# A change to a kernel

A Trainium2 kernel in raw Bass. Each change is traced through the code before it is run; then its result is given, and at the end why.

## The inputs

From the reference program:

~~~python
D_MODEL = 1024
BATCH = 1
SEQ = 256
DEPTH = 2
N_A_LAYERS = DEPTH // 2
N_B_LAYERS = DEPTH - N_A_LAYERS
D_FF = 2816
CONV_WIDTH = 3
N_HEADS = 16
N_KV_GROUPS = 4
HEADS_PER_GROUP = N_HEADS // N_KV_GROUPS
HEAD_DIM = D_MODEL // N_HEADS
N_BRANCH = 3
CMP_BLOCK = 32
CMP_STRIDE = 16
CMP_HIDDEN = 2 * HEAD_DIM
SLC_BLOCK = 64
N_SELECT = 16
WINDOW = 512
Q_BLOCK = 128
N_BUCKETS = 32
MAX_EXACT = N_BUCKETS // 2
MAX_DISTANCE = 4096
EPS = 1e-6
NEG = -1e30
BIG = 1e30
QBLK = 128
NORM_EPS = 1e-6
ROPE_BASE = 10000.0
MAX_POS_OFFSET = 4096
A_HEADS = 8
A_HEAD_DIM = 64
IDX_HEADS = 4
IDX_DIM = 64
DSA_TOPK = 256
A_WIDTH = A_HEADS * A_HEAD_DIM
B_HEADS = 4
B_QK_DIM = 64
B_V_DIM = 128
RET_CHUNK = 128
B_WIDTH = B_HEADS * B_V_DIM
C_HEADS = 4
C_QK_DIM = 64
C_V_DIM = 128
C_WIDTH = C_HEADS * C_V_DIM
D_HEADS = 8
D_NOPE_DIM = 64
D_ROPE_DIM = 32
D_V_DIM = 64
D_Q_LORA = 256
D_KV_LORA = 128
D_WIDTH = D_HEADS * D_V_DIM
EVEN_MIX_WIDTH = A_WIDTH + B_WIDTH
EVEN_IN = sum(EVEN_WIDTHS)
def setup_inputs(seed=0):
    out = dict(first_inputs(seed))
    for name, value in second_inputs(seed + 1).items():
        if name != "x":
            out[name + "_2"] = value
    return out
def setup_inputs(seed=0):
    import zlib
    import numpy as np
    out = dict(_drawn_inputs(seed))
    spreads = {}
    factors = {'ffn2_norm': 3.116,
     'attn_q_norm': 7.746,
     'kv_norm': 5.181,
     'k_norm': 7.448,
     'cmp_pe_k': 4.583,
     'post_norm_2': 3.446,
     'diff_subln_2': 6.727,
     'mla_q_norm_2': 8.0,
     'mla_kv_norm_2': 8.0}
    for name, (base, spread) in spreads.items():
        noise = np.random.default_rng([zlib.crc32(name.encode()), seed]).standard_normal(out[name].shape)
        drawn = base * np.exp(spread * noise) if base else spread * noise
        out[name] = __import__('jax').numpy.asarray(drawn.astype(out[name].dtype))
    for name, factor in factors.items():
        out[name] = (out[name] * factor).astype(out[name].dtype)
    return out
~~~

## The kernel

This version passes the check below. Parts that the changes do not touch are left out, as marked.

~~~python
from contextlib import ExitStack
import numpy as np
import concourse.bass as bass
from concourse import mybir
F32 = mybir.dt.float32
F32R = mybir.dt.float32r
BF16 = mybir.dt.bfloat16
I32 = mybir.dt.int32
ALU = mybir.AluOpType
ACT = mybir.ActivationFunctionType
AX = mybir.AxisListType.X
P = 128
T = 256
# ... lines 14 to 18 left out
ND = 4
# ... lines 20 to 31 left out
C_ID, C_ONE, C_BLK, C_PB, C_PD, C_M, C_DEC, C_FRB, C_FRD, C_PM = (
# ... lines 33 to 68 left out
        row = 32
# ... lines 70 to 74 left out
class Tiles:
    def __init__(self, base, starts):
        self.base, self.starts = base, starts
    def __getitem__(self, key):
        rows, t, cols = key
        return self.base[rows, self.starts[t]:self.starts[t] + T][:, cols]
def build(nc, a, out):
    ctx = ExitStack()
    with ctx:
        def sb(name, shape, dt=F32):
            return ctx.enter_context(nc.sbuf_tensor(name, shape, dt))
        sems = {}
        def S(name):
            if name not in sems:
                sems[name] = ctx.enter_context(nc.semaphore(name))
            return sems[name]
# ... lines 91 to 95 left out
        sqs = sb("sqs", [P, 512])
# ... lines 97 to 106 left out
        gsub, gmq, gmk, gq, gk = par[:, 112:113], par[:, 113:115], par[:, 115:116], par[:, 116:117], par[:, 117:120]
# ... lines 108 to 118 left out
        rt = sb("rt", [P, 512])
        rstd = sb("rstd", [P, 512])
# ... lines 121 to 141 left out
        psum = ctx.enter_context(nc.psum_tensor("psum", [P, 8 * 512], F32))
        bank = [psum[:, 512 * i:512 * (i + 1)] for i in range(8)]
# ... lines 144 to 151 left out
        ident = cst[:, C_ID:C_ID + P]
        blk1 = cst[:, C_BLK:C_BLK + P]
# ... lines 154 to 161 left out
        qT = arena[:, 20:28]
# ... lines 163 to 263 left out
        row = 0
# ... lines 265 to 426 left out
        JOBS = {
            "kv": [fm(0, raw[:, 0:2]), fm(1, raw[:, 2:4]), fm(2, kT[:, 0:2]), nat(3, 0, T, vn[:, 0]),
                   fm(4, kT[:, 2:4]), nat(5, 0, T, vn[:, 1])],
            "q": [fm(0, qT[:, 0:2]), nat(1, 0, 48, gates[:, :, :], ACT.Sigmoid)]
            + [fm(c + 1, qT[:, 2 * c:2 * c + 2]) for c in range(1, 4)],
            "even": [fm(c, bqk[:, 2 * c:2 * c + 2]) for c in range(2)]
            + [fm(2, iq)]
            + [special(3, [("F", 0, lambda w: w[:, 0:P], P), ("F", T, lambda w: w[:, 64:132], 68)],
                       [(ik[64:P], lambda b: b[64:P, 0:T], slice(64, P)),
                        (ik[0:64], lambda b: b[0:64, T:2 * T], slice(0, 64)),
                        (iwT, lambda b: b[64:68, T:2 * T], slice(64, 68))])]
# ... lines 438 to 444 left out
            + [special(1, [("F", 0, lambda w: w[:, 0:P], P)], [(dq[:, 2], lambda b: b[:, 0:T], slice(0, P))])]
            + [special(1, [("F", 0, lambda w: w[:, 64:160], 96)],
                       [(dkr[64:96, :], lambda b: b[64:96, 0:T], slice(64, 96))])]
# ... lines 448 to 465 left out
        def nsa_duos():
            duos = []
            for pair in range(8):
                g, heads = pair // 2, (2 * pair, 2 * pair + 1)
                rows = [slice(0, 64), slice(64, P)]
                q = [qT[r, pair] for r in rows]
                gate = [gates[:, :, 6 * pair + br:6 * pair + br + 4:3].rearrange("p t h -> p h t") for br in range(3)]
                tile = dict(tile=pair, unit=pair, gate=None)
                duos.append(dict(kind="cmp", q=q, k=[kcT[r, g * NC:(g + 1) * NC] for r in rows],
                                 bias=tcmp[:, :].rearrange("p (i n h) -> p h i n", i=2, h=16)[:, 2 * pair:2 * pair + 2],
                                 scale=SQRT_D, v=[vc[:, g * 64:(g + 1) * 64]] * 2, rows=rows, coef=gate[0],
                                 first=True, last=False, **tile))
                for br in range(2):
                    src = [kT if (g % 2) == half else kS for half in range(2)]
                    duos.append(dict(kind="full", q=q, k=[src[i][rows[i], 2 * br + g // 2] for i in range(2)],
                                     bias=t384[:, pair % 2, :, :], scale=SQRT_D,
                                     v=[[vn[:, br, t, g * 64:(g + 1) * 64] for t in range(2)]] * 2, rows=rows,
                                     coef=gate[1 + br], first=False, last=br == 1, **tile))
            return duos
        def even_duos():
            duos = []
            rows = [slice(0, 64), slice(64, P)]
            for pair in range(4):
                duos.append(dict(kind="full", q=[eq[r, pair] for r in rows], k=[ek[r, pair] for r in rows],
                                 bias=dmask[:, None, :].to_broadcast([P, 2, 384]), scale=SQRT_D,
                                 v=[[ev[:, t, h * 64:(h + 1) * 64] for t in range(2)] for h in (2 * pair, 2 * pair + 1)],
                                 rows=rows, coef=None, first=True, last=True, tile=pair, unit=pair, gate=eg[:, pair]))
            return duos
        def odd_duos():
            duos = []
            bias = causal[:, None, :].to_broadcast([P, 2, 384])
            rows = [slice(0, 64), slice(64, P)]
            for h in range(4):
                v = [cv[:, t, h * P:(h + 1) * P] for t in range(2)]
                duos.append(dict(kind="full", q=[cq[r, h] for r in rows], k=[ck[r, h] for r in rows], bias=bias,
                                 scale=SQRT_D, v=[v, v], rows=[slice(0, P)] * 2, coef="lambda", first=True, last=True,
                                 tile=h, unit=h, gate=None))
            for pair in range(4):
                hs = (2 * pair, 2 * pair + 1)
                duos.append(dict(kind="full", q=[q96[0:96, h] for h in hs], k=[k96[0:96, h] for h in hs], bias=bias,
                                 scale=96 ** -0.5, v=[[mv[:, t, h * 64:(h + 1) * 64] for t in range(2)] for h in hs],
                                 rows=rows, coef=None, first=True, last=True, tile=4 + pair, unit=4 + pair,
                                 gate=dg[:, pair]))
            return duos
        STAGES = {"nsa": nsa_duos(), "even": even_duos(), "odd": odd_duos()}
        DBASE, FBASE, UBASE = {}, {}, {}
        m0 = f0 = u0 = 0
        for name, duos in STAGES.items():
            DBASE[name], FBASE[name], UBASE[name] = m0, f0, u0
# ... lines 515 to 519 left out
        TILE_COUNT = {"nsa": {c: c + 1 for c in range(8)}, "even": {0: 9, 1: 10, 2: 11, 3: 12, 4: 13, 5: 13, 6: 14, 7: 14},
                      "odd": {4: 15, 5: 16, 6: 17, 7: 18, 0: 19, 1: 19, 2: 20, 3: 20}}
        @block.tensor
        def _(pe):
            wb = Ring("b")
            n = dict(half=0, rn=0, sq=0, sqn=0, pj=0, ffn=0, hid=0, sa=0, tok=0, copy=0, res=RES)
            mm = nc.tensor.matmul
            pe.sem_inc(wb.free, 2)
            def sum_squares(nacc, w, mat, src=None, dst=None):
                src = sqs[:, :] if src is None else src
                dst = bank[6] if dst is None else dst
                n["sq"] += 1
                pe.wait_ge(S("sq_ready"), n["sq"])
                if dst is bank[6]:
                    pe.wait_ge(S("rt_ready"), n["rn"])
                for t in range(nacc):
# ... lines 536 to 541 stand in the diff
                for j in range(4):
                    n["half"] += 1
                    pe.wait_ge(S("half_ready"), n["half"])
                    m = mm(bank[6][:, 0:T], one1, sqm[:, 2 * j, :], start=j == 0, stop=j == 3)
                m.then_inc(S("ss_ready"), 1)
                n["rn"] += 1
                n["sqn"] += 4
            def sum_pairs():
                pe.wait_ge(S("rt_ready"), n["rn"])
                for j in range(4):
                    pe.wait_ge(S("sqn_ready"), n["sqn"] + j + 1)
                    for t in (2 * j, 2 * j + 1):
                        m = mm(bank[7][:, T:2 * T], one1, sqm[:, t, :], start=t == 0, stop=t == KT - 1)
                m.then_inc(S("ss_ready"), 1)
                n["rn"] += 1
                n["sqn"] += 4
            def turn_rms():
                n["tok"] += 1
                pe.wait_ge(S("rms_ready"), n["tok"])
                for tt in range(2):
                    m = mm(bank[7][:, T - 2 + tt:T - 1 + tt], rln[:, tt * P:(tt + 1) * P], ident[:, 0:1],
                           start=True, stop=True)
                m.then_inc(S("tok_ready"), 1)
            def first_chunk(dsts, cols):
                for k in range(KT):
                    pe.wait_ge(S("gh_ready"), n["hn"] + k + 1)
                    for i, (dst, c) in enumerate(zip(dsts, cols)):
                        wh, wl = c(k)
                        mm(dst, wh, hnh[:, k, :], start=k == 0 and i == 0, stop=False)
                        mm(dst, wl, hnh[:, k, :], start=False, stop=False)
                for k in range(KT):
                    pe.wait_ge(S("hn_ready"), n["hn"] + k + 1)
                    for i, (dst, c) in enumerate(zip(dsts, cols)):
                        m = mm(dst, c(k)[0], hnl[:, k, :], start=False, stop=k == KT - 1 and i == len(dsts) - 1)
                n["hn"] += KT
                return m
            def mm3(dst, wh, wl, xh, xl, start, stop):
                mm(dst, wh, xh, start=start, stop=False)
                mm(dst, wh, xl, start=False, stop=False)
                return mm(dst, wl, xh, start=False, stop=stop)
            def add_rows(i, u, xh, xl, chunks, tiles=None, first=False):
# ... lines 583 to 586 left out
                for o in range(KT):
                    c = slice(o * P, (o + 1) * P)
# ... lines 589 to 593 left out
            def weights(s, g):
                c = slice(g * P, (g + 1) * P)
# ... lines 596 to 602 left out
            def ffn(sums=True, extra=lambda: None, halves=False):
                def up(i, u):
# ... lines 605 to 614 left out
                    for g in range(2):
                        c = slice(g * P, (g + 1) * P)
# ... lines 617 to 640 left out
            def conv():
                def gates_in(i, u):
# ... lines 643 to 650 left out
                    for g, dst in enumerate((bank[b][:, 0:T], bank[b][:, T:2 * T], bank[b + 1][:, 0:T])):
                        if i is FIRST and u == 0 and g < 2:
                            continue
                        if g == 2 and u == 1:
                            pe.wait_ge(S("rt_ready"), n["rn"])
                        if g != 1:
                            pe.wait_ge(S("a_lo"), n["sa"] + 2 * u + g // 2 + 1 + 4 * i)
                        s, c = (n["sa"] + g // 2) % 2, slice(g % 2 * P, g % 2 * P + P)
# ... lines 659 to 675 left out
            def project(name, between=lambda chunk: None):
                jobs = JOBS[name]
                for idx, job in enumerate(jobs):
# ... lines 679 to 695 left out
                    else:
                        for kind, at, cols, m_ in job["parts"]:
                            for k in range(KT):
# ... lines 699 to 702 left out
                                else:
                                    t = slice(m_ * P, (m_ + 1) * P)
# ... lines 705 to 708 left out
                    if idx == 1:
                        turn_rms()
                    if idx == len(jobs) - 1 or jobs[idx + 1]["chunk"] != chunk:
                        between(chunk)
                n["sa"] += len(COLS[name])
            def mix_out(name):
                pe.wait_ge(S("rt_ready"), n["rn"])
                for i, c in enumerate(OUT_ORDER[name]):
                    if c in TILE_COUNT[name]:
                        pe.wait_ge(S("tile_ready"), TILE_COUNT[name][c])
                    add_rows(i // 2, i % 2, hnh[:, c, :], hnl[:, c, :], KT,
# ... lines 720 to 726 stand in the diff
                    between(st)
                    if st < M:
                        g, du = d0 + st, duos[st]
                        x0 = 2 * (g % 2)
# ... lines 731 to 736 stand in the diff
                            for i in range(2):
                                x = mm(bank[x0 + i][:, T:384], q[i][:, 0:P], k[i][:, 0:P], start=True, stop=True)
                        else:
                            for t in range(2):
                                for i in range(2):
                                    x = mm(bank[x0 + i][:, t * NC:(t + 1) * NC], q[i][:, t * P:(t + 1) * P], k[i],
                                           start=True, stop=True)
                        x.then_inc(S("s_ready"), 1)
                    if st >= LAG and st - LAG < M:
                        j = st - LAG
                        g, du = d0 + j, duos[j]
# ... lines 748 to 753 left out
                        for i in range(1 if merged else 2):
                            p, b = probs(g)[:, i], bank[6 + i]
                            if du["kind"] == "full":
                                pe.transpose(b[:, 0:P], p[:, T:384], ident)
                                pe.transpose(b[:, P:T], p[:, 0:P], ident)
                                x = pe.transpose(b[:, T:384], p[:, P:T], ident)
                            else:
                                pe.transpose(b[0:NC, 0:P], p[:, 0:NC], ident)
                                x = pe.transpose(b[0:NC, P:T], p[:, NC:2 * NC], ident)
                        x.then_inc(S("pt_ready"), 1)
                    if st >= LAG + 1:
# ... lines 765 to 772 left out
                        rows = du["rows"]
                        if du["kind"] == "cmp":
                            for i in range(2):
                                x = mm(o[rows[i], 0:T], v_[i], pt[i][0:NC, 0:T], start=first, stop=last)
                        elif du["coef"] == "lambda":
                            mm(o[:, 0:T], v_[0][0], pt[0][:, 0:T], start=True, stop=False)
                            x = mm(o[:, P:T], v_[0][1], pt[0][:, T:384], start=False, stop=True)
                        else:
                            for i in range(2):
                                mm(o[rows[i], 0:T], v_[i][0], pt[i][:, 0:T], start=first, stop=False)
                            for i in range(2):
                                x = mm(o[rows[i], P:T], v_[i][1], pt[i][:, T:384], start=False, stop=last)
# ... lines 785 to 789 left out
            for j in range(4):
                for t in range(2):
                    for tt in range(2):
                        x = pe.transpose(bank[j][:, t * T + tt * P:t * T + (tt + 1) * P],
                                         xn[:, tt, (2 * j + t) * P:(2 * j + t + 1) * P], ident)
# ... lines 795 to 797 left out
            mm(bank[7][0:16, 0:EW], rb[:, :], onehot[:, 0:EW], start=True, stop=True).then_inc(S("rows_ready"), 1)
            mm(bank[5][0:16, 0:EW], rb[:, :], onehot[:, EW:2 * EW], start=True, stop=True).then_inc(S("rows_ready"), 1)
# ... lines 800 to 818 left out
            def kv_between(c):
                if c in (3, 5):
                    sum_squares(1, 512, blk1)
            project("kv", kv_between)
            pe.wait_ge(S("cmp_w_loaded"), 32)
            for v in range(2):
                pe.wait_ge(S("blk_ready"), 8 * (v + 1))
                if v == 1:
                    pe.wait_ge(S("rt_ready"), n["rn"])
                for j in range(16):
                    x = mm(bank[7 - v][:, 0:60], w1s[v][:, j, :], blk[:, v, j, :], start=j == 0, stop=j == 15)
                x.then_inc(S("cmp_ready"), 1)
            ffn(sums=False)
            pe.wait_ge(S("hcmp_ready"), 2)
            def q_between(c):
                if c == 0:
                    mm(bank[0][:, 0:60], w2k[:, :], hcmp[:, 0, :], start=True, stop=True)
                    for g in range(4):
# ... lines 837 to 842 stand in the diff
            pe.wait_ge(S("nsa_in"), 1)
# ... lines 844 to 855 stand in the diff
                for h in heads:
                    r = slice(64 * (h % 2), 64 * (h % 2) + 64)
                    if h >= 2:
                        pe.wait_ge(S("relu_ready"), h - 1)
                    for tt in range(2):
                        x = mm(bank[h % 2][:, tt * T:(tt + 1) * T], iq[r, h // 2, tt * P:(tt + 1) * P], ik[r, :],
                               start=True, stop=True)
                    x.then_inc(S("idx_ready"), 1)
            def retention_scores(heads):
                for h in heads:
                    r = slice(64 * (h % 2), 64 * (h % 2) + 64)
                    q, k = rot[r, h // 2], rot[r, 2 + h // 2]
# ... lines 868 to 870 left out
                    mm(b[:, 0:T], k[:, 0:P], q, start=True, stop=True)
                    mm(b[:, T:384], k[:, P:T], q[:, P:T], start=True, stop=True).then_inc(S("ret_s"), 1)
            def retention_values(heads):
                for h in heads:
# ... lines 875 to 879 left out
                    mm(o[:, 0:T], bv[:, 0, h * P:(h + 1) * P], p[:, 0:T], start=True, stop=False)
                    mm(o[:, P:T], bv[:, 1, h * P:(h + 1) * P], p[:, T:384], start=False, stop=True
                       ).then_inc(S("ret_o"), 1)
            def even_between(c):
                if c == 2:
                    wait_scaled(pe, PJ["q"] + 2)
                    for j in range(2):
                        x = mm(bank[2 + j][:, :], cst[:, C_PB:C_PB + P],
                               bqk[:, 2 * j:2 * j + 2, :], start=True, stop=True)
                    x.then_inc(S("bswap_ready"), 1)
                elif c == 4:
                    wait_scaled(pe, PJ["q"] + 4)
                    pe.wait_ge(S("rt_ready"), n["rn"])
# ... lines 893 to 902 left out
                elif c == 7:
                    wait_finished(pe, PJ["q"] + 6)
                    pe.wait_ge(S("rt_ready"), n["rn"])
# ... lines 906 to 909 left out
                elif c == 10:
                    pe.wait_ge(S("ret_out"), 4)
                    for j in range(2):
                        x = mm(bank[2 + j][:, :], one1, bqk[:, 2 * j:2 * j + 2, :], start=True, stop=True)
                    x.then_inc(S("gn_sum"), 1)
                elif c in (12, 13):
                    sum_squares(1, 512, one1)
# ... lines 917 to 920 left out
            attend("even")
            mix_out("even")
            sum_residual()
            def odd_between(c):
                if c == 2:
                    sum_squares(2, T, one1)
                elif c == 3:
                    sum_squares(1, T, one1)
                elif c == 4:
                    wait_scaled(pe, PJ["even"] + 3)
                    mm(bank[7][64:96, 0:T], cst[64:96, C_PD + 64:C_PD + 96], dkr[64:96, :], start=True, stop=True
                       ).then_inc(S("dkr_swap"), 1)
                elif c == 5:
                    pe.wait_ge(S("latent_w_loaded"), 32)
                    pe.wait_ge(S("lat_ready"), 1)
                    for h in range(8):
                        for k in range(2):
                            x = mm(bank[h // 2][0:96, h % 2 * T:(h % 2 + 1) * T], uq[:, k, h * 96:(h + 1) * 96],
# ... lines 939 to 941 left out
                elif c == 6:
                    pe.wait_ge(S("rt_ready"), n["rn"])
                    pe.wait_ge(S("dkr_turned"), 1)
                    vcols = ukv.rearrange("p (h c) -> p h c", h=8)[:, :, 64:P]
                    for tt in range(2):
                        x = mm(bank[6 + tt][:, :], dq[:, 2, tt * P:(tt + 1) * P], vcols, start=True, stop=True)
                    x.then_inc(S("mv_mm"), 1)
                elif c == 7:
                    for h in range(8):
                        if h % 2 == 0:
                            pe.wait_ge(S("q96_evac"), h // 2 + 1)
                        x = mm(bank[h // 2][0:64, h % 2 * T:(h % 2 + 1) * T], ukv[:, h * P:h * P + 64],
# ... lines 954 to 956 left out
                elif c == 8:
                    for j in range(4):
                        pe.wait_ge(S("k96_evac"), j + 1)
                        mm(bank[j][0:96, :], cst[0:96, C_PD:C_PD + 96], q96[0:96, 2 * j:2 * j + 2, :],
# ... lines 961 to 963 left out
            def sum_heads(st):
                if st in (9, 10):
                    pe.wait_ge(S("max_ready"), DBASE["odd"] + 7)
# ... lines 967 to 970 left out
            for j in range(4):
                half, tt = j // 2, j % 2
                if Y_BANK[j] == 6:
                    pe.wait_ge(S("rt_ready"), n["rn"])
# ... lines 975 to 987 left out
        def _(act):
# ... lines 989 to 1029 left out
            def squares(srcs, dst=None):
                dst = sqs[:, :] if dst is None else dst
                at = 0
                act.wait_ge(S("ss_ready"), n["rn"])
# ... lines 1034 to 1036 left out
                x.then_inc(S("sq_ready"), 1)
            def take_root(w, inv, dst=None, used=0, src=None):
                dst = rt if dst is None else dst
                src = bank[6] if src is None else src
                act.wait_ge(S("ss_ready"), n["rn"] + 1)
                act.wait_ge(S("rt_used"), n["rn"] - used)
                act.activation(dst[:, 0:w], src[:, 0:w], ACT.Sqrt, bias=eps[:, 0:1], scale=inv
                               ).then_inc(S("rt_ready"), 1)
                n["rn"] += 1
# ... lines 1046 to 1049 left out
            def root_residual(src, wait):
                act.wait_ge(S("ss_ready"), n["rn"])
# ... lines 1052 to 1055 left out
                act.wait_ge(S("ss_ready"), n["rn"] + 1)
                act.wait_ge(S("rt_used"), n["rn"])
                act.activation(rt[:, 0:T], bank[6][:, 0:T], ACT.Sqrt, bias=eps[:, 0:1], scale=1.0 / D
                               ).then_inc(S("rt_ready"), 1)
# ... lines 1060 to 1073 left out
            def deferred_norm(g):
                act.wait_ge(S("ss_ready"), n["rn"])
# ... lines 1076 to 1084 left out
            def root_pairs():
                act.wait_ge(S("ss_ready"), n["rn"] + 1)
                act.wait_ge(S("rt_used"), n["rn"])
                act.activation(rt[:, 0:T], bank[7][:, T:2 * T], ACT.Sqrt, bias=eps[:, 0:1], scale=1.0 / D
                               ).then_inc(S("rt_ready"), 1)
# ... lines 1090 to 1157 left out
            def project(name, between=lambda chunk: None):
                jobs = JOBS[name]
                n["pn"] += 1
                for idx, job in enumerate(jobs):
# ... lines 1162 to 1164 left out
                    if idx == 1:
                        act.wait_ge(S("tok_ready"), n["pn"])
                        link(act.activation(rtok, bank[7][:, T - 2:T], ACT.Copy))
                        act.sem_inc(S("tok_copied"), 1)
# ... lines 1169 to 1195 left out
            def attend(name, behind=lambda st: None):
                duos = STAGES[name]
                M, d0 = len(duos), DBASE[name]
                for st in range(M + LAG + 2):
                    if LAG <= st < M + LAG:
                        g = d0 + st - LAG
                        act.wait_ge(S("pt_ready"), g + 1)
                        if g >= 2:
                            act.wait_ge(S("pv_done"), g - 1)
                        r = slice(2 * (g % 2), 2 * (g % 2) + 2)
                        if duos[st - LAG]["coef"] == "lambda":
                            x = act.activation(ptb[:, 2 * (g % 2), :], bank[6][:, 0:384], ACT.Copy)
                        elif duos[st - LAG]["kind"] == "full":
                            x = act.activation(ptb[:, r, :], two_banks(6, P, 384), ACT.Copy)
                        else:
                            x = act.activation(ptb[0:NC, r, 0:T], two_banks(6, NC, T), ACT.Copy)
                        x.then_inc(S("pt_copied"), 1)
                    if name == "nsa" and st >= LAG + 2 and duos[st - LAG - 2]["last"]:
                        du = duos[st - LAG - 2]
                        act.wait_ge(S("pv_done"), d0 + st - LAG - 1)
                        act.activation(hnh[:, du["tile"], :], bank[4 + du["unit"] % 2][:, 0:T], ACT.Copy
                                       ).then_inc(S("o_hi"), 1)
                    if st < M:
                        g = d0 + st
                        act.wait_ge(S("max_ready"), g + 1)
                        if duos[st]["kind"] == "cmp":
                            p = probs(g)[:, :, 0:2 * NC]
                            x = act.activation(p, p, ACT.Exp)
                        else:
                            for m in range(2):
                                r, p = 2 * (g % ND) + m, probs(g)[:, m]
                                for lo, hi, i in ((0, T, 1), (T, 384, 0)):
                                    x = act.activation(p[:, lo:hi], p[:, lo:hi], ACT.Exp, scale=-1.0,
                                                       bias=nmx[:, r, i:i + 1], accum_out=sm[:, r, i:i + 1])
                        x.then_inc(S("exp_ready"), 1)
                    behind(st)
# ... lines 1232 to 1238 left out
            for half in range(2):
                k = slice(4 * half, 4 * half + 4)
# ... lines 1241 to 1250 left out
            act.sem_inc(S("a_hi"), 1)
# ... lines 1252 to 1255 left out
            act.dma_start(posi[:, :], a["positions_2"].to_broadcast([P, T])).then_inc(S("rest_loaded"), 16)
# ... lines 1257 to 1271 left out
            def kv_between(c):
# ... lines 1273 to 1275 left out
                elif c in (3, 5):
                    take_root(512, 1.0 / 64)
            project("kv", kv_between)
            first_two("ffn")
            act.wait_ge(S("pj_ready"), n["pj"])
            for t in range(KT):
                gained(G_FFN1_1, t)
            for v in range(2):
                act.wait_ge(S("cmp_ready"), v + 1)
                act.activation(hcmp[:, v, :], bank[7 - v][:, 0:60], ACT.Gelu_apprx_tanh).then_inc(S("hcmp_ready"), 1)
            ffn(G_FFN1_1, "q", sums=False)
            deferred_norm(G_MIX_1)
            def q_between(c):
                if c == 0:
                    act.wait_ge(S("kc_ready"), 1)
                    act.activation(vc[:, :], bank[1][0:NC, 0:T], ACT.Copy)
# ... lines 1292 to 1302 stand in the diff
            ffn(G_FFN2_1, "even")
            deferred_norm(G_PRE_0)
            def even_between(c):
                if c == 4:
                    act.wait_ge(S("widx_turned"), 1)
                    act.activation(widx[:, :, :].rearrange("p t h -> p (t h)"), bank[6][:, 0:8], ACT.Copy
                                   ).then_inc(S("widx_ready"), 1)
                if c in (4, 6):
                    for h in (c - 4, c - 3):
                        act.wait_ge(S("idx_ready"), h + 1)
                        if h >= 2:
                            act.wait_ge(S("score_done"), h - 1)
# ... lines 1315 to 1320 left out
                if c in (12, 13):
                    take_root(512, 1.0 / P, (rt, sqs)[c - 12], c - 12)
# ... lines 1323 to 1329 left out
            attend("even")
# ... lines 1331 to 1334 left out
            def odd_between(c):
# ... lines 1336 to 1338 left out
                elif c == 2:
                    take_root(T, 1.0 / 256)
                    squares([(dq[:, 2, :], T)])
                elif c == 3:
                    take_root(T, 1.0 / 128)
# ... lines 1344 to 1362 left out
            def c_norm(st):
                if st in (7, 9):
                    j = (st - 7) // 2
                    act.wait_ge(S("c_out"), j + 1)
                    squares([(cq[:, 2 * j:2 * j + 2, :].rearrange("p t c -> p (t c)"), 512)], (sqs[:, :], rstd[:, :])[j])
                elif st in (10, 11):
                    take_root(512, 1.0 / P, (rt, sqs)[st - 10], st - 10, bank[st - 10])
            attend("odd", c_norm)
# ... lines 1371 to 1378 left out
        def _(v):
            link = Link(v, "dve_link")
            n = dict(rn=0, ffn=0, hid=0, acc=0, sa=0, ra=0, gh=0, sqn=0, pj=0, copy=0)
            v.sem_inc(S("a_free"), 2)
            v.sem_inc(S("hid_ready"), 2)
            v.sem_inc(S("gs_ready"), 2)
            v.sem_inc(S("conv_ready"), 2)
            def inverse_root(w):
                v.wait_ge(S("rt_ready"), n["rn"] + 1)
                link(v.reciprocal(rstd[:, 0:w], rt[:, 0:w]))
                v.sem_inc(S("rt_used"), 1)
                n["rn"] += 1
            def inverse_rms(tokens=False):
                v.wait_ge(S("rt_ready"), n["rn"] + 1)
                link(v.reciprocal(rln, rt[:, 0:T]))
                v.sem_inc(S("rt_used"), 1)
                if tokens:
                    v.sem_inc(S("rms_ready"), 1)
                n["rn"] += 1
            def lo_a(w=T, i=0, u=0):
# ... lines 1399 to 1403 left out
                v.sem_inc(S("a_free"), 1)
# ... lines 1405 to 1446 left out
            def residual(scale, g=None):
# ... lines 1448 to 1454 left out
                v.sem_inc(wb_free, 1)
# ... lines 1456 to 1458 left out
            def post_residual(g, following=None, last=False):
# ... lines 1460 to 1466 left out
                v.sem_inc(wb_free, 1)
# ... lines 1468 to 1485 left out
            def ffn(g, after, sums=True, tasks={}):
# ... lines 1487 to 1489 left out
                def step(i, u, more=True):
                    hs, gs = (n["hid"] + u) % 2, (n["ffn"] + u) % 2
                    v.wait_ge(S("gu_ready"), n["ffn"] + u + 1 + 2 * i)
                    v.tensor_tensor(tmp[:, gs, :].rearrange("p (g c) -> p g c", g=2),
                                    bank[4 + gs][:, :].rearrange("p (g c) -> p g c", g=2),
                                    rln[:, None, :].to_broadcast([P, 2, T]), ALU.mult).then_inc(S("gs_ready"), 1)
# ... lines 1496 to 1526 left out
            def conv(after):
                r2 = rstd[:, 0:T]
                link(v.memset(tmp[:, 0, 0:2], 0.0))
                def first_lows(half):
# ... lines 1531 to 1534 left out
                    if half:
                        x.then_inc(S("a_lo"), 1)
                        v.wait_ge(S("a_lo"), n["sa"] + 1)
                        v.sem_inc(S("a_free"), 1)
# ... lines 1539 to 1563 left out
                def lo_conv(i, u, j):
# ... lines 1565 to 1570 left out
                    v.sem_inc(S("a_free"), 1)
# ... lines 1572 to 1588 left out
            def attend(name, between=lambda st: None, behind=lambda st: None):
# ... lines 1590 to 1592 left out
                for st in range(M + back):
                    between(st)
                    if st < M:
                        g, du = d0 + st, duos[st]
                        x0, r = 2 * (g % 2), slice(2 * (g % ND), 2 * (g % ND) + 2)
                        v.wait_ge(S("s_ready"), g + 1)
# ... lines 1599 to 1618 left out
                    if 1 <= st <= M:
# ... lines 1620 to 1626 left out
                        if du["coef"] is None:
                            v.reciprocal(rs[:, r, :], sm[:, r, :]).then_inc(S("rs_ready"), 1)
# ... lines 1629 to 1652 left out
                    if st >= back and duos[st - back]["last"]:
# ... lines 1654 to 1668 left out
                        if name == "nsa":
                            v.wait_ge(S("o_evac"), u0_ + du["unit"] + 1)
                            v.sem_inc(S("tile_ready"), 1)
# ... lines 1672 to 1674 left out
                        elif tile % 2:
                            v.wait_ge(S("o_evac"), u0_ + du["unit"] + 1)
                            v.sem_inc(S("c_out"), 1)
# ... lines 1678 to 1693 left out
            for half in range(2):
# ... lines 1695 to 1699 left out
                k = slice(4 * half, 4 * half + 4)
# ... lines 1701 to 1704 left out
            v.sem_inc(S("a_lo"), 1)
            v.sem_inc(S("a_free"), 1)
            n["sqn"] += 4
            lo_first("ffn", 1)
            def copy_parameters():
# ... lines 1710 to 1712 left out
                v.sem_inc(S("par_ready"), 1)
            def reduce_angle(ang, col):
# ... lines 1715 to 1722 left out
                v.sem_inc(S("ang_ready"), 1)
# ... lines 1724 to 1741 left out
            def kv_between(c):
                if c in (3, 5):
# ... lines 1744 to 1746 left out
                    link(v.scalar_tensor_tensor(kk, kk, gk[:, 1 + r:2 + r], rstd[:, :], ALU.mult, ALU.mult))
            project("kv", kv_between)
            v.sem_inc(S("kT_ready"), 1)
# ... lines 1750 to 1753 left out
            lo_first("q", 1)
            def normed_queries(j):
                inverse_root(512)
                qq = qT[:, 2 * j:2 * j + 2, :].rearrange("p t c -> p (t c)")
                link(v.scalar_tensor_tensor(qq, qq, gq[:, 0:1], rstd[:, :], ALU.mult, ALU.mult))
            def q_between(c):
                if c == 1:
                    inverse_root(60)
                    link(v.scalar_tensor_tensor(kcT[:, :], kcT[:, :], gk[:, 0:1], rstd[:, 0:60], ALU.mult, ALU.mult))
                elif c in (2, 3):
                    normed_queries(c - 2)
# ... lines 1765 to 1782 stand in the diff
            attend("nsa", late_queries)
            mix_rest("nsa")
            lo_first("ffn", 0)
            residual(1.0, G_FFN2_1)
            lo_first("ffn", 1)
            ffn(G_FFN2_1, "even")
            residual(0.5, G_PRE_0)
            lo_first("even", 1)
            def rotate(i):
                link(v.tensor_tensor(rot[:, i, :], bank[2 + i // 2][:, i % 2 * T:(i % 2 + 1) * T], rope[:, 1, :],
                                     ALU.mult))
                link(v.tensor_tensor(tmp[:, 0, 0:T], bqk[:, i, :], rope[:, 0, :], ALU.mult))
                return link(v.tensor_tensor(rot[:, i, :], rot[:, i, :], tmp[:, 0, 0:T], ALU.add))
            def index_sums(heads):
                for h in heads:
# ... lines 1798 to 1805 left out
                    v.sem_inc(S("score_done"), 1)
# ... lines 1807 to 1812 left out
            def group_root(j):
                v.wait_ge(S("rt_ready"), n["rn"] + 1)
                link(v.reciprocal(rstd[:, 0:512], (rt, sqs)[j][:, 0:512]))
                v.sem_inc(S("rt_used"), 1)
                n["rn"] += 1
            def group_norm(j):
                r2 = bqk[:, 2 * j:2 * j + 2, :].rearrange("p t c -> p (t c)")
                g2 = bg[:, 2 * j:2 * j + 2, :].rearrange("p t c -> p (t c)")
                link(v.tensor_tensor(r2, r2, rstd[:, :], ALU.mult))
# ... lines 1822 to 1836 left out
            def even_between(c):
# ... lines 1838 to 1842 left out
                elif c == 3:
                    rotate(2)
                    rotate(3)
                    v.sem_inc(S("rot_ready"), 1)
# ... lines 1847 to 1859 left out
                elif c == 10:
                    v.wait_ge(S("gn_sum"), 1)
                    for j in range(2):
                        r2 = bqk[:, 2 * j:2 * j + 2, :].rearrange("p t c -> p (t c)")
                        link(v.scalar_tensor_tensor(r2, bank[2 + j][:, :], -1.0 / P, r2, ALU.mult, ALU.add))
                        v.sem_inc(S("gn_centered"), 1)
# ... lines 1866 to 1871 left out
            v.sem_inc(S("dsa_in"), 1)
            attend("even", behind=lambda st: group_root(0) if st == len(STAGES["even"]) else None)
# ... lines 1874 to 1884 left out
            r = slice(64, 96)
# ... lines 1886 to 1893 left out
            def odd_between(c):
                if c == 0:
# ... lines 1896 to 1899 left out
                    v.sem_inc(S("lam_in"), 1)
# ... lines 1901 to 1910 left out
                elif c == 4:
                    v.wait_ge(S("dkr_swap"), 1)
                    link(v.tensor_tensor(tmp[r, 0, 0:T], bank[7][r, 0:T], rope[r, 3, :], ALU.mult))
                    v.sem_inc(S("dkr_turned"), 1)
# ... lines 1915 to 1931 left out
            v.sem_inc(S("odd_in"), 1)
            def c_norm(j):
                v.wait_ge(S("rt_ready"), n["rn"] + (1, 2)[j == 0])
                link(v.reciprocal(rstd[:, 0:512], (rt, sqs)[j][:, 0:512]))
                v.sem_inc(S("rt_used"), 1)
# ... lines 1937 to 1952 left out
        def _(g):
            g.sem_inc(S("b_lo"), 2)
# ... lines 1955 to 1967 left out
            def rows(chunks_):
# ... lines 1969 to 1976 left out
            g.dma_start(lamp[:, :, :], a["diff_lambda_2"].to_broadcast([P, 4, 64])).then_inc(S("lamp_loaded"), 16)
            after_first_a("ffn")
            for c in range(FC):
# ... lines 1980 to 1982 left out
                if c % 2 and c < 16:
                    q = slice(8 * (c - 1), 8 * (c + 1))
                    g.dma_start(fscr[q].rearrange("q h m -> h q m"),
                                frow[0:16, None, 0:BW].to_broadcast([16, 16, BW])).then_inc(S("bias_stored"), 16)
# ... lines 1987 to 2012 left out
            def attend(name):
                for st, du in enumerate(STAGES[name]):
                    g_ = DBASE[name] + st
                    g.wait_ge(S("rs_ready"), g_ + 1)
                    if du["kind"] == "cmp" or du["coef"] == "lambda":
                        continue
                    for i in range(2):
                        r, p = 2 * (g_ % ND) + i, probs(g_)[:, i, 0:T]
                        x = g.tensor_scalar(p, p, rs[:, r, 1:2], None, ALU.mult)
                    x.then_inc(S("p1_scaled"), 1)
# ... lines 2023 to 2056 left out
~~~

## The check

Each version is built for the chip and then run in the instruction-level simulator with its race detector on. The run must end, and the outputs must be finite and agree with the reference within bounds. A version can fail by a data race, a semaphore race, a deadlock, NaN or inf, wrong values, a read of memory that it has not written, or a refusal by the build. The simulator fills memory that was never written with NaN and refuses most reads of bytes that still belong to an earlier tile.

## Change 1, to the kernel above

~~~diff
--- before.py
+++ after.py
@@ -536,6 +536,22 @@
                     m = mm(dst[:, 0:w], mat, src[:, t * w:(t + 1) * w], start=t == 0, stop=t == nacc - 1)
                 m.then_inc(S("ss_ready"), 1)
                 n["rn"] += 1
+            def sum_heads_compact():
+                n["sq"] += 1
+                pe.wait_ge(S("sq_ready"), n["sq"])
+                pe.wait_ge(S("rt_ready"), n["rn"])
+                for r in range(4):
+                    m = mm(bank[6][32 * r:32 * r + 32, 0:P], blk1[:, 48:80], sqs[:, r * P:(r + 1) * P],
+                           start=True, stop=True)
+                m.then_inc(S("ss_ready"), 1)
+                n["rn"] += 1
+            def spread_late(u, x0):
+                pe.wait_ge(S("late_inv"), u // 2 + 1)
+                for i in range(2):
+                    r = 2 * (u % 2) + i
+                    rows = slice(32 * r, 32 * r + 32)
+                    mm(bank[x0 + i][:, 384:512], rstd[rows, T:384], rstd[rows, u // 2 * P:(u // 2 + 1) * P],
+                       start=True, stop=True)
             n["hn"] = 0
             def sum_residual():
                 pe.wait_ge(S("rt_ready"), n["rn"])
@@ -720,7 +736,7 @@
                              (row_tile(wbh, wah, i), row_tile(wbl, wal, i)), i == 0)
                 n["res"] += RES
                 wb.advance(KT)
-            def attend(name, between=lambda st: None):
+            def attend(name, between=lambda st: None, ahead=lambda st, x0: None):
                 duos = STAGES[name]
                 M, d0, u0_ = len(duos), DBASE[name], UBASE[name]
                 for st in range(M + LAG + 1):
@@ -731,6 +747,7 @@
                         q, k = du["q"], du["k"]
                         if g >= 2:
                             pe.wait_ge(S("max_ready"), g - 1)
+                        ahead(st, x0)
                         if du["kind"] == "full":
                             for i in range(2):
                                 mm(bank[x0 + i][:, 0:T], q[i][:, P:T], k[i], start=True, stop=True)
@@ -837,6 +854,8 @@
                         x = mm(bank[1][0:NC, g * 64:(g + 1) * 64], hcmp[:, 1, g * NC:(g + 1) * NC], w2v[:, :],
                                start=True, stop=True)
                     x.then_inc(S("kc_ready"), 1)
+                elif c == 4:
+                    sum_heads_compact()
                 else:
                     sum_squares(1, 60 if c == 1 else 512, blk1)
             project("q", q_between)
@@ -844,12 +863,12 @@
             pe.wait_ge(S("swap_kT"), 32)
             def nsa_between(st):
                 if st == 1:
-                    sum_squares(1, 512, blk1)
+                    sum_heads_compact()
                 elif st == 3:
                     pe.wait_ge(S("rt_ready"), n["rn"])
                 elif st in (12, 15, 18, 21):
                     pe.wait_ge(S("late_queries"), st // 3 - 3)
-            attend("nsa", nsa_between)
+            attend("nsa", nsa_between, lambda st, x0: spread_late(st // 3 - 2, x0) if st in (6, 9, 12, 15) else None)
             mix_out("nsa")
             ffn()
             def index_scores(heads):
@@ -1292,11 +1311,11 @@
                     link(act.activation(kcT[:, :], bank[0][:, 0:60], ACT.Copy))
                     squares([(kcT[:, :], 60)])
                 else:
-                    take_root(60 if c == 1 else 512, 1.0 / 64)
+                    take_root({1: 60, 4: P}.get(c, 512), 1.0 / 64)
                     wait_scaled(act, PJ["kv"] + (1 if c == 1 else c + 1))
                     squares(pair(qT, c - 1))
             project("q", q_between)
-            take_root(512, 1.0 / 64, sqs, 1)
+            take_root(P, 1.0 / 64, sqs, 1)
             attend("nsa", lambda st: hi_row(st - 14) if st in (14, 15) else None)
             mix_rest("ffn")
             deferred_norm(G_FFN2_1)
@@ -1765,18 +1784,24 @@
             project("q", q_between)
             wait_finished(v, PJ["q"])
             def late_queries(st):
-                if st in (6, 9, 12, 15):
-                    j, t = 2 + (st - 6) // 6, (st // 3) % 2
-                    if t == 0:
-                        v.wait_ge(S("rt_ready"), n["rn"] + 1)
-                    link(v.reciprocal(rstd[:, 0:T], (rt if j == 2 else sqs)[:, t * T:(t + 1) * T]))
-                    x = v.scalar_tensor_tensor(qT[:, 2 * j + t, :], qT[:, 2 * j + t, :], gq[:, 0:1], rstd[:, 0:T],
-                                               ALU.mult, ALU.mult)
-                    link(x)
+                if st == 2:
+                    link(v.reduce_sum(rstd[:, 384:386], ident[:, 0:P:16].rearrange("p (r h) -> p h r", h=2), AX))
+                    link(v.tensor_copy(rstd[:, T:384].rearrange("p (h c) -> p h c", h=2),
+                                       rstd[:, 384:386, None].to_broadcast([P, 2, 64])))
+                elif st in (3, 5):
+                    j = st // 4
+                    v.wait_ge(S("rt_ready"), n["rn"] + 1)
+                    link(v.reciprocal(rstd[:, j * P:(j + 1) * P], (rt, sqs)[j][:, 0:P]))
+                    v.sem_inc(S("late_inv"), 1)
+                    v.sem_inc(S("rt_used"), 1)
+                    n["rn"] += 1
+                elif st in (6, 9, 12, 15):
+                    t, g = 2 + st // 3, DBASE["nsa"] + st
+                    v.wait_ge(S("s_ready"), g + 1)
+                    qq = qT[:, t, :].rearrange("p (h c) -> p h c", h=2)
+                    spread = psum.rearrange("p (b c) -> p b c", c=512)[:, 2 * (g % 2):2 * (g % 2) + 2, 384:512]
+                    link(v.scalar_tensor_tensor(qq, qq, gq[:, 0:1], spread, ALU.mult, ALU.mult))
                     v.sem_inc(S("late_queries"), 1)
-                    if t == 1:
-                        v.sem_inc(S("rt_used"), 1)
-                        n["rn"] += 1
             gc = gates[:, 0, 0:48:3]
             link(v.tensor_scalar(gc, gc, cst[:, C_PM:C_PM + 1], None, ALU.mult))
             v.sem_inc(S("nsa_in"), 1)
~~~

### Trace

1. The hunks in order.
 a. PE gains `sum_heads_compact` (sqs into bank 6, columns 0:128) and `spread_late` (rstd into columns 384:512 of banks x0 and x0+1, semaphore `late_inv`).
 b. PE `attend` takes `ahead`, called after the `max_ready` wait.
 c. PE `q_between` at c == 4 and `nsa_between` at st == 1 use the compact sum; `ahead` fires at st 6, 9, 12, 15.
 d. ACT roots for c == 4 and for the last pair shrink to P columns.
 e. DVE `late_queries` builds a selector at st 2, inverts at st 3 and 5, and scales qT from PSUM at st 6, 9, 12, 15.

2. Compact sum. `blk1[:, 48:80]` has columns 48..63 for head rows 0..63 and 64..79 for rows 64..127, given the per-head block of ones implied by the 1/64 scale. For r = 0..3, output rows 32r..32r+31 take `sqs[:, r*P:(r+1)*P]`: tile r//2 of the pair, token half r%2. Rows 32r..32r+15 hold head 0, the next 16 head 1. Starts 0, 32, 64, 96 are legal column tiles, as the Trainium skill "TensorE: Matmul & The Clock Gate" states. Each matmul has start and stop set, in its own quadrant, so no clearing harms another. All 128 rows of columns 0:128 are written before ACT reads `src[:, 0:w]` with w = 128, so no unwritten byte is read.

3. Do the counters still match? PE increments n["sq"] and n["rn"] once per compact call, as `sum_squares` did, and gives one `ss_ready`. It waits for `sq_ready` and for `rt_ready` at n["rn"], so the previous ACT read of bank 6 has ended. ACT still makes one `rt_ready` per root. DVE still gives two `rt_used` in `late_queries`, at st 3 and 5 instead of 9 and 15. Totals are unchanged and each has one producer in the printed lines.

4. Which root is which? ACT at c = 1, 2, 3 roots kcT, pair 0, pair 1. At c = 4 it roots pair 2 into rt, then squares pair 3. The final root goes to sqs with `used` = 1. DVE at st 3 has j = 3//4 = 0 and reads rt; at st 5 j = 1 and reads sqs. Writes are rstd 0:128 and 128:256. The final root overwrites sqs[:, 0:128] only after `ss_ready`, when PE has finished reading sqs. This agrees.

5. Selector: would summing identity columns give 1 or 16 contributions? `ident[:, 0:P:16]` gives columns 0, 16, ..., 112; index 2r+h is column 32r+16h. After the reduction over r, h = 0 is 1 only on partitions 0, 32, 64, 96; h = 1 only on 16, 48, 80, 112. The copy broadcasts each to 64 columns, filling rstd 256:384. A 32-row block thus has one nonzero row per output head. The spread product gives inverse row 32r for output rows 0..63 and row 32r+16 for 64..127. No factor 16 appears. The scratch 384:386 is written before its read, with `link` between.

6. Spread, u by u. st 6: u 0, `late_inv` >= 1, r = 0, 1, inverse columns 0:128, tile 4. st 9: u 1, r = 2, 3, tile 5. st 12: u 2, `late_inv` >= 2, r = 0, 1, columns 128:256, tile 6. st 15: u 3, r = 2, 3, tile 7. DVE has t = 2 + st//3 = 4, 5, 6, 7. Index i is the token half, matching qq's h. The view of psum selects banks 0, 1 for g = 6 and 12 and banks 2, 3 for g = 9 and 15, equal to x0. Shapes are [P, 2, 128] on both inputs; only one input is in PSUM and the output is SBUF fp32.

7. Ordering of spread data. Both operands come from DVE; `late_inv` follows `link(v.reciprocal(...))`, and the selector was linked earlier. At st 5 DVE writes 128:256 while PE at st 6 may read 0:128 and 256:384, disjoint. DVE reads the spread after `s_ready` >= g+1, given by the last score matmul. The TensorE page states matmuls complete in program order, so the earlier spreads have landed. The bank is rewritten at g+2 after `max_ready` >= g+1, which DVE gives in the body after `between(st)`. Whether the omitted `attend` lines touch rstd cannot be seen.

8. Can it hang? PE at st 6 needs `max_ready` 5 and `late_inv` 1; DVE passes st 3 and 4 without needing PE st 6. PE at st 12 needs `late_inv` 2 from DVE st 5. DVE at st 5 needs the final root, fed by PE st 1 and made before ACT enters `attend`. The added `s_ready` wait at st 6 is the same value the DVE body waits for next. PE st 12, 15, 18, 21 wait for `late_queries` 1..4, produced at st 6, 9, 12, 15. No cycle.

9. Does the second start in a bank damage data? Spread uses columns 384:512 and the following cmp scores use 0:2*NC. Start clears bits, not bytes, and every matmul there is complete in itself. Data survives.

10. Could the row tiles collide? At st 9 spread i = 0 uses rows 64:96 into bank 2, i = 1 uses rows 96:128 into bank 3; then cmp i = 0 uses rows 0:64 into bank 2. These rows are disjoint, and the Trainium skill "PSUM — Partial Sum Buffer" says TensorE writes from different row tiles of one tiling mode into one bank and quadrant may collide when simultaneous. No semaphore separates them. At st 6 the first tile overlaps rows 0:64, a weaker case. Whether the simulator flags same-queue PE writes to disjoint columns is not shown.

11. Weighing. Values, counts, lifetimes and waits close. The riskiest new access is the spread column range: its DVE read closes through `s_ready`, while its write beside the cmp scores stays a possible bank conflict by row tile. That is possible rather than certain, and queue order covers the bytes themselves. The forecast is a pass, with a bank conflict as the leading alternative.

Verdict before the run: it passes the check (chance of passing: 73 in 100).

### Result

The version passed the check.

## Why change 1 passed

A near version failed with a data race:

~~~text
PsumBankConflict: PSUM bank conflict (core 0): PE WRITE(psum) and the earlier DVE READ(psum) both use PSUM bank 0, partitions 0-31, and nothing orders them: the earlier instruction is DVE instruction #596 and engine PE is only synchronized with DVE instructions through #593.
[cut]
~~~

From that version to this one (the hunks that bear on the fault; one other is left out):

~~~diff
--- before.py
+++ after.py
@@ -546,12 +546,11 @@
                 m.then_inc(S("ss_ready"), 1)
                 n["rn"] += 1
-            def spread_late(j):
-                pe.wait_ge(S("late_inv"), j + 1)
-                if j >= 1:
-                    pe.wait_ge(S("late_queries"), j)
-                for r in range(4):
+            def spread_late(u, x0):
+                pe.wait_ge(S("late_inv"), u // 2 + 1)
+                for i in range(2):
+                    r = 2 * (u % 2) + i
                     rows = slice(32 * r, 32 * r + 32)
-                    m = mm(bank[r][:, 384:512], rstd[rows, T:384], rstd[rows, j * P:(j + 1) * P], start=True, stop=True)
-                m.then_inc(S("late_spread"), 1)
+                    mm(bank[x0 + i][:, 384:512], rstd[rows, T:384], rstd[rows, u // 2 * P:(u // 2 + 1) * P],
+                       start=True, stop=True)
             n["hn"] = 0
             def sum_residual():
@@ -749,4 +748,5 @@
                         if g >= 2:
                             pe.wait_ge(S("max_ready"), g - 1)
+                        ahead(st, x0)
                         if du["kind"] == "full":
                             for i in range(2):
@@ -867,9 +867,7 @@
                 elif st == 3:
                     pe.wait_ge(S("rt_ready"), n["rn"])
-                elif st in (6, 11):
-                    spread_late(st // 11)
-                elif st in (12, 18):
-                    pe.wait_ge(S("late_queries"), st // 6 - 1)
-            attend("nsa", nsa_between)
+                elif st in (12, 15, 18, 21):
+                    pe.wait_ge(S("late_queries"), st // 3 - 3)
+            attend("nsa", nsa_between, lambda st, x0: spread_late(st // 3 - 2, x0) if st in (6, 9, 12, 15) else None)
             mix_out("nsa")
             ffn()
@@ -1798,9 +1796,9 @@
                     v.sem_inc(S("rt_used"), 1)
                     n["rn"] += 1
-                elif st in (8, 13):
-                    j = st // 8 + st // 13
-                    v.wait_ge(S("late_spread"), j)
-                    qq = qT[:, 2 + 2 * j:4 + 2 * j, :].rearrange("p t (h c) -> p (t h) c", h=2)
-                    spread = psum.rearrange("p (b c) -> p b c", c=512)[:, 0:4, 384:512]
+                elif st in (6, 9, 12, 15):
+                    t, g = 2 + st // 3, DBASE["nsa"] + st
+                    v.wait_ge(S("s_ready"), g + 1)
+                    qq = qT[:, t, :].rearrange("p (h c) -> p h c", h=2)
+                    spread = psum.rearrange("p (b c) -> p b c", c=512)[:, 2 * (g % 2):2 * (g % 2) + 2, 384:512]
                     link(v.scalar_tensor_tensor(qq, qq, gq[:, 0:1], spread, ALU.mult, ALU.mult))
                     v.sem_inc(S("late_queries"), 1)
~~~

The easiest place to break is the spread write into score banks that DVE still reads. In the near version `spread_late` ran from `between(st)` at st 6 and wrote `bank[r]` for r = 0..3, guarded by `late_inv` only. PE's last `max_ready` wait was then the one at st 5, value 4, covering duos 0 to 3. Duo 4 sits in banks 0 and 1, so DVE could still be reading bank 0. The message gives PE against a DVE read of bank 0, synchronized through #593 while the read is #596; that this read is duo 4's score read is likely.

Now `ahead(st, x0)` stands after `pe.wait_ge(S("max_ready"), g - 1)`. At g = 6 this waits for 5, so duo 4 is finished, and the write touches only banks 0 and 1. Duo 5's banks 2 and 3 are left alone. The scaling read waits for `s_ready` at g + 1, incremented by the last score matmul, which follows the spread. DVE makes that read in `between(st)`, before its body for the same duo, so the next use of those banks waits for it through `max_ready`. The rule, any two engines on one bank and quadrant need an order, is in the message and the Trainium skill's PSUM page.

The trace in hindsight. The forecast was right. Step 7 decided it: `s_ready` covers the DVE read, and `max_ready` at g + 1 holds off the rewrite at g + 2. It did not spell out the mirror case, `max_ready` at g - 1 before the spread write, which is what the near version lacked. Step 10 is false in "a weaker case": at st 6 the second spread reads rows 32:64 into bank 1, and cmp i = 1 then reads rows 64:128 into bank 1, as disjoint as at st 9. The result shows the simulator does not flag that pair here; on a chip it is not run. Step 2 took the contents of `blk1` from the 1/64 scale, and step 7 left DVE's omitted `attend` lines open; the pass supports both.

To carry over. When a helper writes into spare columns of a double-buffered score bank, check that its call comes after the wait that frees that very bank, and that it touches no bank of the other buffer; disjoint columns do not separate two engines.
